# A change to a kernel

A Trainium2 kernel in raw Bass for eight cores. Each change is traced through the code before it is run; then its result is given, and at the end why.

## The inputs

From the reference program:

~~~python
D_MODEL = 2048
BATCH = 4
SEQ = 2048
DEPTH = 1
DEC_BATCH = 128
DEC_SEQ = 8
N_META = 16
SSD_HEADS = 32
SSD_HEAD_DIM = 64
SSD_D_INNER = SSD_HEADS * SSD_HEAD_DIM
SSD_GROUPS = 2
SSD_STATE = 128
SSD_CONV = 4
SSD_CONV_DIM = SSD_D_INNER + 2 * SSD_GROUPS * SSD_STATE
ML_HEADS = 8
ML_QK_DIM = 128
ML_V_DIM = 256
ML_D_INNER = ML_HEADS * ML_V_DIM
MIX_WIDTH = SSD_D_INNER + ML_D_INNER
D_FF = 5632
FFN_CONV = 3
CHUNK = 128
EPS = 1e-6
IN_SIZES = [SSD_D_INNER,
            SSD_CONV_DIM,
            SSD_HEADS,
            ML_HEADS * ML_QK_DIM,
            ML_HEADS * ML_QK_DIM,
            ML_D_INNER,
            ML_HEADS,
            ML_HEADS,
            ML_D_INNER]
IN_COLS = int(sum(IN_SIZES))
IN_SPLITS = [int(s) for s in np.cumsum(IN_SIZES)[:-1]]
def setup_inputs(seed: int = 0) -> dict:
    key = jax.random.key(seed)
    ks = jax.random.split(key, 32)
    f32 = jnp.float32
    nrm = lambda kk, shape, s: jax.random.normal(kk, shape, f32) * s
    dt0 = jnp.exp(jax.random.uniform(ks[16], (DEPTH, SSD_HEADS), f32, math.log(1e-3), math.log(1e-1)))
    return {
        "x_prompt": nrm(ks[0], (BATCH, SEQ, D_MODEL), 1.0),
        "x_sample": nrm(ks[1], (DEC_BATCH, DEC_SEQ, D_MODEL), 1.0),
        "state_ssd_conv": nrm(ks[2], (DEPTH, DEC_BATCH, SSD_CONV - 1, SSD_CONV_DIM), 1.0),
        "state_ssd": nrm(ks[3], (DEPTH, DEC_BATCH, SSD_HEADS, SSD_HEAD_DIM, SSD_STATE), 0.1),
        "state_mlstm_C": nrm(ks[4], (DEPTH, DEC_BATCH, ML_HEADS, ML_QK_DIM, ML_V_DIM), 0.1),
        "state_mlstm_n": jnp.abs(nrm(ks[5], (DEPTH, DEC_BATCH, ML_HEADS, ML_QK_DIM), 0.5)),
        "state_mlstm_m": nrm(ks[6], (DEPTH, DEC_BATCH, ML_HEADS), 0.5),
        "state_ffn_conv": nrm(ks[7], (DEPTH, DEC_BATCH, FFN_CONV - 1, 2 * D_FF), 1.0),
        "meta_tokens": nrm(ks[8], (N_META, D_MODEL), 1.0),
        "norm1_w": 1.0 + nrm(ks[9], (DEPTH, D_MODEL), 0.02),
        "w_in": nrm(ks[10], (DEPTH, D_MODEL, IN_COLS), D_MODEL ** -0.5),
        "ssd_conv_w": nrm(ks[11], (DEPTH, SSD_CONV, SSD_CONV_DIM), SSD_CONV ** -0.5),
        "ssd_conv_b": nrm(ks[12], (DEPTH, SSD_CONV_DIM), 0.02),
        "ssd_dt_bias": dt0 + jnp.log(-jnp.expm1(-dt0)),
        "ssd_A_log": jnp.log(jax.random.uniform(ks[13], (DEPTH, SSD_HEADS), f32, 1.0, 16.0)),
        "ssd_D": 1.0 + nrm(ks[14], (DEPTH, SSD_HEADS), 0.02),
        "ssd_norm_w": 1.0 + nrm(ks[15], (DEPTH, SSD_D_INNER), 0.02),
        "ml_i_bias": nrm(ks[17], (DEPTH, ML_HEADS), 0.1) - 1.0,
        "ml_f_bias": jax.random.uniform(ks[18], (DEPTH, ML_HEADS), f32, 3.0, 6.0),
        "ml_norm_w": 1.0 + nrm(ks[19], (DEPTH, ML_D_INNER), 0.02),
        "w_out": nrm(ks[20], (DEPTH, MIX_WIDTH, D_MODEL), MIX_WIDTH ** -0.5),
        "norm2_w": 1.0 + nrm(ks[21], (DEPTH, D_MODEL), 0.02),
        "w_up": nrm(ks[22], (DEPTH, D_MODEL, 2 * D_FF), D_MODEL ** -0.5),
        "ffn_conv_w": nrm(ks[23], (DEPTH, FFN_CONV, 2 * D_FF), FFN_CONV ** -0.5),
        "ffn_conv_b": nrm(ks[24], (DEPTH, 2 * D_FF), 0.02),
        "w_down": nrm(ks[25], (DEPTH, D_FF, D_MODEL), D_FF ** -0.5),
        "final_norm_w": 1.0 + nrm(ks[26], (D_MODEL,), 0.02),
    }
~~~

## The kernel

This version passes the check below. Parts that the changes do not touch are left out, as marked.

~~~python
import contextlib
import numpy as np
import concourse.bass as bass
import concourse.mybir as mybir
from concourse.bass_utils import run_bass_kernel_spmd
F32 = mybir.dt.float32
BF16 = mybir.dt.bfloat16
AF = mybir.ActivationFunctionType
ALU = mybir.AluOpType
AX = mybir.AxisListType
D = 2048
KC = 16
# ... lines 13 to 15 left out
EPS = 1e-6
# ... lines 17 to 19 left out
CF, LF = 9, 114
# ... lines 21 to 26 left out
LT = [LF] * 9 + [128]
# ... lines 28 to 64 left out
for n_, (name_, _) in enumerate(UNITS):
# ... lines 66 to 69 left out
    def __init__(self, at, by=1):
        self.at = at
# ... lines 72 to 103 left out
    st = []
# ... lines 105 to 119 left out
ORDER = [9] + list(range(9))
PREVC = {c: p for p, c in zip(ORDER, ORDER[1:])}
# ... lines 122 to 125 left out
QKV_STEPS = merge([("qk", n, h) for n in range(QK_SEGS) for h in range(2)] + halves("v", 40), QKV_SIDE)
O_STEPS = merge(halves("o", 40),
                [("ml", 9), ("cl", 0), ("cl", 1), ("kt", 9), ("kq", 9, 0), ("kq", 9, 1), ("sn0",), ("mp", 0, 0), ("mp", 0, 1)] +
# ... lines 129 to 138 stand in the diff
def build_nc(at):
    nc = bass.Bass("TRN2", target_bir_lowering=False)
    def din(name, shape, dt=F32):
# ... lines 142 to 161 left out
    with es:
        es.enter_context(nc.allow_non_contiguous_dma(reason="small strided state layouts"))
        def sb(name, shape, dt=F32):
            return es.enter_context(nc.sbuf_tensor(name, list(shape), dt))
        PS = es.enter_context(nc.psum_tensor("ps", [128, 4096], F32))
        def bank(i, n=1):
            return PS[:, i * 512:(i + n) * 512]
        def bankb(i):
            return PS[:, i * 512:(i + 1) * 512].bitcast(BF16)
# ... lines 171 to 177 stand in the diff
        rden = sb("rden", [128, 4, 8]); rsm = sb("rsm", [128, 2])
        AB = 197120
        arena = sb("arena", [128, AB // 2], BF16)
        def vb(off, n):
            assert off % 4 == 0 and off + 2 * n <= AB, (off, n)
            return arena[:, off // 2:off // 2 + n]
# ... lines 184 to 188 left out
        sel2, selT = cf[:, CF_SEL:CF_SEL + 16], cf[0:16, CF_SELT:CF_SELT + 128]
        identb, neg0, neg2 = cb[:, CB_ID:CB_ID + 128], cb[:, CB_N0:CB_N0 + 128], cb[:, CB_N2:CB_N2 + 128]
        onesb, sel2b, sel3 = cb[:, CB_ONE:CB_ONE + 1], cb[:, CB_SEL2:CB_SEL2 + 16], cb[:, CB_SEL3:CB_SEL3 + 32]
# ... lines 192 to 202 left out
        GT0 = R3 + 46160
# ... lines 204 to 208 left out
        sk = vf(GT0 + 7040, 80).rearrange("p (c h) -> p c h", c=10)
        thr = vf(GT0 + 7360, 80).rearrange("p (c h) -> p c h", c=10)
        decm = vf(GT0 + 7680, 72).rearrange("p (c h) -> p c h", c=9)
# ... lines 212 to 214 left out
        Sst, Sb, Cst = vf(SB0, 2048), vb(SB0 + 8192, 2048), vf(SB0 + 12288, 2048)
        WK = SB0 + 20480
# ... lines 217 to 249 left out
        o_ = [WK]
        def f4(n):
            v = vf(o_[0], n)
            o_[0] += 4 * n
            return v
        def f2(n):
            v = vb(o_[0], n)
            o_[0] += 2 * n
            return v
# ... lines 259 to 269 left out
        o_[0] = zst_base
# ... lines 271 to 274 left out
        etmp = [f4(512) for _ in range(2)]
        dtmp = vf(et_off, 1024)
        MT = [f2(512) for _ in range(2)]
        zs = f4(2048)
        snw = f4(2048)
        ybf = xtail
        assert o_[0] <= END, (o_[0], END)
# ... lines 282 to 293 stand in the diff
        CSb2 = vf(o_[0], 2048)
        v_c = [f2(2048), v_c1]
        yml = f2(2048)
        ml_base = o_[0]
        mnw = f4(2048)
        ob = [f4(512) for _ in range(5)]
        qm = [vb(R3 + 36928 + 4608 + 2048 * i, 1024).rearrange("p (h t) -> p h t", h=8) for i in range(2)]
        CSb = [f4(2048), f4(2048), CSb2]
        ks = [vb(SB0 + 4096, 1024), vb(SB0 + 10240, 1024)]
        assert o_[0] <= END, (o_[0], END)
# ... lines 304 to 310 stand in the diff
        hm = [vf(R3 + 36928 + 4616 * j, T) for j in range(16)]
        sq2, acc2 = vf(R3 + 36928 + 4616 * 16, T), vf(R3 + 36928 + 4616 * 17, T)
        xn2 = ygM
        gT = vb(R3, 44 * TY).rearrange("p (k t) -> p k t", k=44)
# ... lines 315 to 326 left out
        s_pe = sem("pe_done"); s_act = sem("act_done"); s_dve = sem("dve_done"); s_pool = sem("pool_done")
# ... lines 328 to 344 left out
        n_SSi, n_SSo, n_CSi, n_CSo = ([[Count(at, 16) for _ in range(2)] for _ in range(3)] for _ in range(4))
        n_zst, n_ob = ([Count(at, 16) for _ in range(n)] for n in (4, 5))
        n_qk, n_og = ([Count(at, 16) for _ in range(2)] for _ in range(2))
        n_hm, n_hmo, n_h2 = ([Count(at, 16) for _ in range(4)] for _ in range(3))
        def h64(ap):
            return ap.rearrange("p (h q) -> p h q", q=64)
        def chunk(c):
# ... lines 352 to 357 stand in the diff
            return LX[i - 9], xnT[:, :, OX[i - 9]:OX[i - 9] + LX[i - 9]]
        def xin_v(i):
            L = nm_src(i)[0]
# ... lines 361 to 365 left out
        def pe_prog(e):
# ... lines 367 to 582 left out
            for st in QKV_STEPS:
# ... lines 584 to 615 left out
                elif st[0] == "bt":
                    c = st[1]
                    L, off, _, _ = chunk(c)
                    if c != 9:
# ... lines 620 to 623 left out
                        e.wait_ge(s_act, at["exp", PREVC[c], 7])
# ... lines 625 to 627 left out
                elif st[0] == "yi":
                    c, hf = st[1:]
                    L, off, _, _ = chunk(c)
                    if hf == 0:
                        e.wait_ge(s_dve, at["yadd", PREVC[c], 1])
# ... lines 633 to 639 left out
                elif st[0] == "b":
                    c, hq = st[1:]
                    L, off, neg, _ = chunk(c)
# ... lines 643 to 696 left out
            def kq(c, hf, b):
                L, _, _, _ = chunk(c)
# ... lines 699 to 701 left out
                m.then_inc(s_pe, pe("kq", c, hf))
            def kt(c):
# ... lines 704 to 706 left out
                m.then_inc(s_pe, pe("kt", c))
            for st in O_STEPS:
# ... lines 709 to 716 left out
                elif st[0] == "kt":
                    e.wait_ge(s_qk[1], at["qk_in", 9])
                    kt(9)
                elif st[0] == "kq":
                    kq(9, st[2], 2 + st[2])
# ... lines 722 to 734 stand in the diff
                    if i == 0:
                        e.wait_ge(s_dve, at["qmks", q])
                    if i % 2 == 0:
                        e.wait_ge(s_act, at["Cscs", q, hf])
                        for h in range(4 * hf, 4 * hf + 4):
                            e.matmul(bank(2 + h // 2)[:, (h % 2) * 256:(h % 2) * 256 + 256], lhsT=qm[q % 2][:, h, :], rhs=Csc[hf][:, (h % 4) * 256:(h % 4) * 256 + 256],
                                     start=False, stop=q == 15 and h % 2 == 1)
                            m = e.matmul(bank(6)[:, h:h + 1], lhsT=qm[q % 2][:, h, :], rhs=nscs[:, q, h:h + 1], start=False, stop=q == 15 and h == 7)
                        m.then_inc(s_pe, pe("nums", q, hf))
# ... lines 744 to 753 left out
            for st in P1_STEPS:
# ... lines 755 to 767 left out
                        m.then_inc(s_pe, pe("p1", n))
                        if sg == 2:
                            at["w_used", ("p", j)] = pe.n
# ... lines 771 to 792 stand in the diff
                    L = LT[c]
                    e.wait_ge(s_dve, at["WT", c, hf])
                    e.wait_ge(s_act, at["Csc", c, hf])
# ... lines 796 to 813 stand in the diff
                    L = LT[c]
                    if i:
                        e.wait_ge(s_dve, at["C_add", c, i - 1])
                    elif c:
# ... lines 818 to 824 stand in the diff
            e.wait_ge(s_dve, at["C_add", 8, 3])
            e.wait_ge(s_dve, at["yml", 8, 1])
            for j in range(16):
                if j >= 2:
                    e.wait_ge(s_dve, at["hm", j - 2])
                chan_block("p", 16 + j, 0, ygM, SEG_T, 3 * (j % 2), ("p2", j))
# ... lines 831 to 836 left out
            for j in range(44):
                for gv in range(2):
                    b0 = 3 * ((gv + 1) % 2)
# ... lines 840 to 848 left out
            for j in range(16):
                b0 = 3 * (j % 2)
                if j >= 2:
                    e.wait_ge(s_dve, at["h2", j - 2])
                for kc in range(44):
# ... lines 854 to 859 left out
                    if i % 16 == 15:
                        m.then_inc(s_pe, pe("w_used", ("dn", i // 16)))
# ... lines 862 to 868 left out
        def act_prog(e):
            def own():
                e.wait_ge(s_act, act.n)
            def nm_sq(i):
# ... lines 873 to 878 left out
                e.activation(out=sq_v(i), in_=xin_v(i), func=AF.Square).then_inc(s_act, act("nm_sq", i))
            def nm_rt(i):
# ... lines 881 to 885 left out
                e.activation(out=rbt[i % 2][:, 0:L], in_=bank(b)[:, 0:L], func=AF.Sqrt, bias=EPS).then_inc(s_act, act("nm_rt", i))
            def soft(tag, g, L, n):
# ... lines 888 to 890 left out
                e.activation(out=g["T1"][0:L, 0:n], in_=g["T1"][0:L, 0:n], func=AF.Ln, bias=1.0).then_inc(s_act, act("l1", tag))
# ... lines 892 to 903 left out
            for blk in range(19):
                if blk < 18:
# ... lines 906 to 909 left out
                    e.activation(out=cbufP[i][:, 3:3 + PT], in_=bank(3 * i, 3)[:, 0:PT], func=AF.Copy).then_inc(s_act, act("pconv_in", blk))
                    own()
                    e.activation(out=caccP[i][:, 0:PT], in_=cbufP[i][:, 3:3 + PT], func=AF.Identity, bias=cbi[:, blk:blk + 1], scale=cw[:, blk, 3:4]).then_inc(s_act, act("ptap", blk))
# ... lines 913 to 916 left out
            for st in PK_STEPS:
                if st[0] == "pxt":
# ... lines 919 to 922 left out
                    e.activation(out=x_tokp[0:LP, hf * 1024:hf * 1024 + 1024], in_=bankb(6)[0:LP, :], func=AF.Copy).then_inc(s_act, act("px_tok", c, hf))
                elif st[0] == "pbt":
# ... lines 925 to 928 left out
                    e.activation(out=B_tokp[0:LP, :], in_=bankb(6)[0:LP, 0:256], func=AF.Copy).then_inc(s_act, act("pB_tok", c))
            e.wait_ge(s_pe, at["psu", 8])
            e.wait_ge(s_dve, at["kst", 17])
            e.activation(out=Sst, in_=bank(2, 4), func=AF.Copy).then_inc(s_act, act())
            own()
            e.activation(out=Sb, in_=Sst, func=AF.Copy).then_inc(s_act, act("S_pre"))
            at["Sb", 0, 0] = at["Sb", 0, 1] = act.n
            def C_pre(cbk):
                e.wait_ge(s_pe, at["pC", 9 * cbk + 8])
                e.activation(out=Cst[:, cbk * 512:cbk * 512 + 512], in_=bank(6 + cbk % 2), func=AF.Copy).then_inc(s_act, act("C_pre", cbk))
            for st in PV_STEPS:
# ... lines 940 to 943 left out
                else:
# ... lines 945 to 948 left out
                    e.activation(out=vst[n % 3][0:LP, :], in_=bank(n % 2)[0:LP, :], func=AF.Copy).then_inc(s_act, act("vst", n))
# ... lines 950 to 955 left out
            for tag, g, L, cs, NC in (("f", gF, LF, slice(0, 9), 9), ("s", gS, 128, slice(9, 10), 1)):
# ... lines 957 to 960 left out
                e.activation(out=ecum[0:L, cs, :], in_=Wv[0:L, :, 0:32], func=AF.Exp).then_inc(s_act, act())
# ... lines 962 to 977 left out
            for blk in range(21):
                if blk < 20:
# ... lines 980 to 990 left out
                    e.activation(out=cacc[i][:, 0:CW1 - 3], in_=cb_[:, 3:CW1], func=AF.Identity, bias=cbi[:, blk:blk + 1], scale=cw[:, blk, 3:4]).then_inc(s_act, act("tap", blk))
# ... lines 992 to 998 left out
            def x_tok_ev(c, hf, b):
                L = LT[c]
                e.wait_ge(s_pe, at["xt", c, hf])
                if c != 9 and hf == 0:
                    e.wait_ge(s_pe, at["py", PREVC[c], 7])
                    e.wait_ge(s_dve, at["dadd", PREVC[c]])
                    e.wait_ge(s_dve, at["xtail", PREVC[c]])
                e.activation(out=x_tok[0:L, hf * 1024:hf * 1024 + 1024], in_=bankb(b)[0:L, :], func=AF.Copy).then_inc(s_act, act("x_tok", c, hf))
            def B_tok_ev(c, b):
# ... lines 1008 to 1013 left out
                e.activation(out=B_tok[0:L, :], in_=bankb(b)[0:L, 0:256], func=AF.Copy).then_inc(s_act, act("B_tok", c))
            own()
            for st in Z_STEPS:
# ... lines 1017 to 1032 left out
                elif st[0] == "sp":
# ... lines 1034 to 1037 left out
                    e.activation(out=Sbs[hf], in_=SS[q % 3][:, hf * 1024:hf * 1024 + 1024], func=AF.Copy).then_inc(s_act, act("Sbs", q, hf))
# ... lines 1039 to 1043 left out
            for st in QKV_STEPS:
                if st[0] in ("qk", "v"):
# ... lines 1046 to 1052 left out
                    if st[0] == "qk":
                        w_ = QKSEG[n % 3][1]
                        e.activation(out=qst[m % 3][:, 0:w_], in_=bank(n % 3)[:, 0:w_], func=AF.Copy).then_inc(s_act, act("qk_ev", n))
                    else:
                        L = LT[n % 10]
                        e.activation(out=qst[m % 3][0:L, :], in_=bank(n % 3)[0:L, :], func=AF.Copy).then_inc(s_act, act("v_ev", n))
                elif st[0] == "xt":
                    x_tok_ev(st[1], st[2], 7)
                elif st[0] == "bt":
                    c = st[1]
                    L = LT[c]
                    if c != 9:
                        B_tok_ev(c, 7)
                        e.wait_ge(s_dve, at["mt", PREVC[c], 7])
                    e.wait_ge(s_pe, at["CB", c])
                    e.activation(out=CBs[0:L, :, 0:L], in_=bank(3)[0:L, 0:256].rearrange("p (g t) -> p g t", g=2)[:, :, 0:L], func=AF.Copy).then_inc(s_act, act("CB_sb", c))
# ... lines 1069 to 1077 left out
                elif st[0] == "su" and st[1] < 8:
# ... lines 1079 to 1081 left out
                    e.activation(out=Sb[:, hf * 1024:hf * 1024 + 1024], in_=Sst[:, hf * 1024:hf * 1024 + 1024], func=AF.Copy).then_inc(s_act, act("Sb", c + 1, hf))
                elif st[0] == "g":
# ... lines 1084 to 1087 left out
                    e.activation(out=zs[0:L, :], in_=y[0:L, :], func=AF.Square, accum_out=ssqS[0:L, c:c + 1]).then_inc(s_act, act())
                    own()
                    if c != 9:
                        e.wait_ge(s_dve, at["ybf", PREVC[c]])
                    e.activation(out=rsm[0:L, 0:1], in_=ssqS[0:L, c:c + 1], func=AF.Sqrt, bias=EPS, scale=1.0 / D).then_inc(s_act, act("ssqS", c))
                elif st[0] == "yt":
# ... lines 1094 to 1096 left out
                    e.activation(out=ygS[:, hf * 8:hf * 8 + 8, off:off + L], in_=bankb(7).rearrange("p (j t) -> p j t", j=8)[:, :, 0:L], func=AF.Copy).then_inc(s_act, act("ygT", c, hf))
# ... lines 1098 to 1102 left out
            for st in O_STEPS:
                if st[0] == "o":
# ... lines 1105 to 1111 left out
                    e.activation(out=ob[n % 5][0:L, :], in_=bank(n % 2)[0:L, :], func=AF.Tanh, scale=0.5).then_inc(s_act, act("o_ev", n))
                    if n >= 2:
                        og_store(n - 2)
                elif st[0] == "mp":
                    q, hf = st[1:]
                    e.wait_ge(s_CSi[q % 3][hf], at["CS_in", q, hf])
                    if q:
                        e.wait_ge(s_pe, at["nums", q - 1, hf])
                    else:
                        e.wait_ge(s_dve, at["nnew"])
                    for j in range(4):
                        h = 4 * hf + j
                        m = e.activation(out=Csc[hf][:, j * 256:j * 256 + 256], in_=CSb[q % 3][:, h * 256:h * 256 + 256], func=AF.Copy, scale=decms[:, h, q:q + 1])
                    m.then_inc(s_act, act("Cscs", q, hf))
            og_store(38)
# ... lines 1127 to 1140 stand in the diff
                for hf in range(2):
                    e.wait_ge(s_CSo[i][hf], at["CS_out", (15, 13, 14)[i], hf])
            for st in P1_STEPS:
                if st[0] == "sfin":
                    e.wait_ge(s_pe, at["nums", 15, 1])
# ... lines 1146 to 1157 stand in the diff
                    sq_heads(c, hf, 4)
                    rt_heads(c, hf)
                elif st[0] in ("yn", "sy"):
                    c, hf = (9, st[1]) if st[0] == "sy" else st[1:]
                    L, off = LT[c], OT[c]
                    e.wait_ge(s_pe, at["yn", c, hf])
                    e.activation(out=ygM[:, hf * 8:hf * 8 + 8, off:off + L], in_=bankb(7).rearrange("p (j t) -> p j t", j=8)[:, :, 0:L], func=AF.Copy).then_inc(s_act, act("ygM", c, hf))
            for j in range(16):
# ... lines 1166 to 1168 left out
                e.activation(out=sq2, in_=hm[j], func=AF.Square).then_inc(s_act, act("sq2", j))
            e.wait_ge(s_pe, at["n2"])
            e.activation(out=acc2, in_=bank(0, 3)[:, 0:T], func=AF.Sqrt, bias=EPS).then_inc(s_act, act("r2"))
# ... lines 1172 to 1174 left out
            for j in range(44):
                for gv in range(2):
# ... lines 1177 to 1184 left out
                    e.activation(out=cb_[:, 0:FT], in_=ps[:, 0:FT], func=AF.Copy).then_inc(s_act, act())
                    e.activation(out=cbs[:, :, 2:10], in_=pss, func=AF.Copy).then_inc(s_act, act())
                    e.wait_ge(s_fh[(j // 4) % 3], at["fh_in", j // 4])
                    e.activation(out=cbs[:, :, 0:2], in_=fhv, func=AF.Copy).then_inc(s_act, act())
                    e.activation(out=pff[:, jj, :], in_=ps[:, FT - 2:FT], func=AF.Copy).then_inc(s_act, act())
                    own()
                    e.activation(out=fhv, in_=pss[:, :, 6:8], func=AF.Copy).then_inc(s_act, act("up_in", j, gv))
                    e.activation(out=ac[:, 0:CW2 - 2], in_=cb_[:, 2:CW2], func=AF.Identity, bias=fbi[:, jj:jj + 1], scale=fw[:, jj, 2:3]).then_inc(s_act, act("ftap", j, gv))
                e.wait_ge(s_dve, at["fconv", j, 0])
                e.activation(out=caf[0][:, 0:CW2 - 2], in_=caf[0][:, 0:CW2 - 2], func=AF.Silu).then_inc(s_act, act("g_silu", j))
            for j in range(16):
                for si, (o, n) in enumerate(SEG_Y):
# ... lines 1197 to 1199 left out
                    e.activation(out=sqf, in_=h2[j][:, o:o + n], func=AF.Square).then_inc(s_act, act("sqf", j, si))
            for si, (o, n) in enumerate(SEG_Y):
                e.wait_ge(s_pe, at["nf", si])
                e.activation(out=accf[:, o:o + n], in_=bank(si)[:, 0:n], func=AF.Sqrt, bias=EPS).then_inc(s_act, act("rf", si))
        def dve_prog(e):
            def own():
                e.wait_ge(s_dve, dve.n)
            def tt(out, a, b, op, *ev):
                return e.tensor_tensor(out=out, in0=a, in1=b, op=op).then_inc(s_dve, dve(*ev))
            def stt(out, a, s, b, op0, op1, *ev):
                return e.scalar_tensor_tensor(out=out, in0=a, scalar=s, in1=b, op0=op0, op1=op1).then_inc(s_dve, dve(*ev))
            def copy(out, a, *ev):
                return e.tensor_copy(out=out, in_=a).then_inc(s_dve, dve(*ev))
            def recip(out, a, *ev):
                return e.reciprocal(out=out, in_=a).then_inc(s_dve, dve(*ev))
            def nm(i):
# ... lines 1216 to 1218 left out
                if i >= 9:
                    if i >= 11:
                        e.wait_ge(s_pe, at["nm_ps", i - 2])
                    e.tensor_reduce(out=sst[i % 2][:, 0:L], in_=sq_v(i).rearrange("p k t -> p t k"), axis=AX.X, op=ALU.add).then_inc(s_dve, dve("nm_red", i))
# ... lines 1223 to 1284 left out
            e.tensor_scalar(out=gP["SK"][0:LP, :], in0=gP["SK"][0:LP, :], scalar1=QKS, scalar2=None, op0=ALU.mult).then_inc(s_dve, dve("sk", "p"))
# ... lines 1286 to 1327 left out
            for tag, g, L, NC in (("f", gF, LF, 9), ("s", gS, 128, 1)):
                def v3(ap, w, L=L, NC=NC):
                    return ap[0:L, 0:w * NC].rearrange("p (c h) -> p c h", c=NC)
                cs = slice(0, 9) if tag == "f" else slice(9, 10)
# ... lines 1332 to 1394 left out
            for tag, g, L, cs, NC in (("f", gF, LF, slice(0, 9), 9), ("s", gS, 128, slice(9, 10), 1)):
# ... lines 1396 to 1399 left out
                e.wait_ge(s_act, at["sk", tag])
                e.tensor_scalar(out=sk[0:L, cs, :], in0=sk[0:L, cs, :], scalar1=QKS, scalar2=None, op0=ALU.mult).then_inc(s_dve, dve("gates_done"))
# ... lines 1402 to 1411 left out
            for st in Z_STEPS:
# ... lines 1413 to 1418 left out
                elif st[0] == "sp":
                    q, hf = st[1:]
                    r = q % 2
                    if hf == 0:
# ... lines 1423 to 1428 left out
                        e.tensor_scalar(out=Bm[r], in0=B_tok[:, :], scalar1=sel2[:, q:q + 1], scalar2=None, op0=ALU.mult).then_inc(s_dve, dve("CmBm", q))
# ... lines 1430 to 1456 left out
            for st in QKV_STEPS:
# ... lines 1458 to 1470 left out
                elif st[0] == "b":
                    c, hq = st[1:]
                    L = LT[c]
                    if hq == 1 and c != 9:
                        e.wait_ge(s_pe, at["yt", PREVC[c], 1])
# ... lines 1476 to 1497 left out
                elif st[0] == "g":
# ... lines 1499 to 1504 left out
                    recip(rsm[0:L, 1:2], rsm[0:L, 0:1])
# ... lines 1506 to 1508 left out
                    else:
                        e.wait_ge(s_pe, at["su", c, 1])
                    stt(ybf[0:L, :], y[0:L, :], rsm[0:L, 1:2], snw[0:L, :], ALU.mult, ALU.mult, "ybf", c)
# ... lines 1512 to 1525 stand in the diff
                    if hf == 0:
                        continue
                    cbk, c = n // 10, n % 10
                    L = LT[c]
# ... lines 1530 to 1539 left out
                elif st[0] == "sn0":
# ... lines 1541 to 1546 left out
                    copy(nscs[:, :, :], nnew[:, :, :])
                    own()
                    tt(nnew[:, :, :], nnew[:, :, :], nupd[:, :].rearrange("p (h s) -> p s h", h=8), ALU.add, "nnew")
                elif st[0] == "mp" and st[2] == 0:
                    q, r = st[1], st[1] % 2
                    if q >= 2:
# ... lines 1553 to 1559 stand in the diff
                        e.wait_ge(s_CSi[q % 3][i // 2], at["CS_in", q, i // 2])
                    e.wait_ge(s_act, at["Cscs", q, i // 2])
                    e.wait_ge(s_pe, at["cus", q, i])
                    for j in range(2):
# ... lines 1564 to 1584 stand in the diff
                    if c != 9:
                        e.wait_ge(s_pe, at["yn", PREVC[c], 1])
                for j in range(4):
                    h = 4 * hf + j
                    stt(yml[0:L, h * 256:(h + 1) * 256], bank(b0 + j // 2)[0:L, (j % 2) * 256:(j % 2) * 256 + 256], f_[:, j:j + 1], og[c % 2][0:L, h * 256:(h + 1) * 256],
                        ALU.mult, ALU.mult, "yml", c, hf)
            for st in P1_STEPS:
                if st[0] == "p1":
# ... lines 1593 to 1596 left out
                    o, w_ = QKSEG[sg]
                    e.wait_ge(s_pe, at["p1", n])
                    e.wait_ge(s_xr[j % 3], at["xr_in", j])
# ... lines 1600 to 1640 stand in the diff
                tt(hm[j], hm[j], bank(3 * (j % 2), 3)[:, 0:T], ALU.add, "hm", j)
                e.wait_ge(s_act, at["sq2", j])
                own()
                if j == 0:
                    copy(acc2, sq2, "acc2", j)
                else:
                    tt(acc2, acc2, sq2, ALU.add, "acc2", j)
# ... lines 1648 to 1668 left out
            for j in range(16):
                e.wait_ge(s_pe, at["dn", j])
# ... lines 1671 to 1687 left out
        def pool_prog(e):
# ... lines 1689 to 1691 left out
            e.memset(ssqM[:], 0.0).then_inc(s_pool, pool("zeroed"))
# ... lines 1693 to 1697 left out
        def sp_prog(e):
# ... lines 1699 to 1748 left out
            for st in QKV_STEPS:
# ... lines 1750 to 1762 left out
                elif st[0] == "b" and st[2] == 0 and st[1] != 9:
                    e.wait_ge(s_act, at["ssqS", PREVC[st[1]]])
# ... lines 1765 to 1774 left out
            def ml_load(c):
                r = c % 2
                L, o = LT[c], OT[c]
                e.dma_start(out=qc[r][:, :, 0:L], in_=qks[0, :, :, o:o + L]).then_inc(s_qk[r], n_qk[r]())
                e.dma_start(out=kc_[r][:, :, 0:L], in_=qks[1, :, :, o:o + L]).then_inc(s_qk[r], n_qk[r]())
                for r0, r1 in cut(L):
                    e.dma_start(out=v_c[r][r0:r1, :], in_=vsp[c, r0:r1, :]).then_inc(s_qk[r], n_qk[r]("qk_in", c))
# ... lines 1782 to 1809 left out
            def xr_load(j):
                if j >= 3:
                    e.wait_ge(s_h1[j % 3], at["h1_out", j - 3])
                e.dma_start(out=h1b[j % 3], in_=xres[j]).then_inc(s_xr[j % 3], n_xr[j % 3]("xr_in", j))
            for st in P1_STEPS:
# ... lines 1815 to 1818 left out
                elif st[0] == "ml":
                    c = st[1]
                    if c == 1:
                        e.wait_ge(s_dve, at["yml", 9, 1])
                        e.wait_ge(s_pe, at["cus", 15, 3])
                    elif c:
                        e.wait_ge(s_dve, at["yml", c - 2, 1])
                        e.wait_ge(s_pe, at["cu", c - 2, 3])
                    ml_load(c)
                    og_load(c)
                elif st[0] == "p1" and st[2] and st[1] % 3 == 2:
# ... lines 1830 to 1837 stand in the diff
            e.wait_ge(s_pe, at["yn", 8, 1])
            e.wait_ge(s_pst, at["p_C"])
            for i in range(3):
                e.wait_ge(s_h1[i], at["h1_out", 15 - (15 - i) % 3])
# ... lines 1842 to 1887 left out
        for _ in range(3):
# ... lines 1889 to 1903 left out
def weight_map(w):
# ... lines 1905 to 1920 left out
    dn = chan_units(w_dn)
# ... lines 1922 to 1959 left out
    for L in lens:
# ... lines 1961 to 1994 left out
        st = {k: w[k][0, sl] for k in ("state_ssd_conv", "state_ssd", "state_mlstm_C", "state_mlstm_n", "state_mlstm_m", "state_ffn_conv")}
# ... lines 1996 to 2020 left out
~~~

## The check

Each version is built for the chip and then run in the instruction-level simulator with its race detector on. The run must end, and the outputs must be finite and agree with the reference within bounds. A version can fail by a data race, a semaphore race, a deadlock, NaN or inf, wrong values, a read of memory that it has not written, or a refusal by the build. The simulator fills memory that was never written with NaN and refuses most reads of bytes that still belong to an earlier tile.

## Change 1, to the kernel above

~~~diff
--- before.py
+++ after.py
@@ -129,10 +129,12 @@
                 [s for q in range(16) for s in ([("ms", q, 0), ("ms", q, 1)] + ([("mp", q + 1, 0)] if q < 15 else []) + [("ms", q, 2), ("ms", q, 3)] +
                                                 ([("mp", q + 1, 1)] if q < 15 else []))])
 def ml_steps(c):
-    st = [("ml", c + 1)] if c < 8 else []
-    st += [("kt", c), ("kq", c, 0), ("cd", c), ("kq", c, 1), ("nu", c, 0), ("cu", c, 0), ("cu", c, 1), ("nu", c, 1), ("cu", c, 2), ("cu", c, 3)]
+    def nxt(*st):
+        return [st] if c < 8 else []
+    st = nxt("ml", c + 1) + [("nu", c, 0), ("cu", c, 0), ("cu", c, 1)] + nxt("kt", c + 1) + [("ho", c, 0)] + nxt("cs", c + 1, 0)
+    st += [("nu", c, 1)] + nxt("kq", c + 1, 0) + [("cu", c, 2), ("cu", c, 3)] + nxt("kq", c + 1, 1) + [("ho", c, 1)] + nxt("cs", c + 1, 1)
     return st + [("yn", c, 0), ("yn", c, 1)]
-P1_SIDE = [("sfin",), ("sy", 0), ("sy", 1)]
+P1_SIDE = [("sfin",), ("cs", 0, 0), ("cs", 0, 1), ("sy", 0), ("sy", 1), ("kt", 0), ("kq", 0, 0), ("kq", 0, 1)]
 for c_ in range(9):
     P1_SIDE += ml_steps(c_)
 P1_STEPS = [("og", 9), ("ml", 0)] + merge([("p1", n, h) for n in range(48) for h in range(2)], P1_SIDE)
@@ -171,7 +173,7 @@
         cf = sb("cfs", [128, CF_N]); cb = sb("cbs", [128, CB_N], BF16); pp = sb("pps", [128, PP_N])
         gw = sb("gw", [128, KC, 48], BF16)
         halo_s = sb("halo_s", [128, 20, 16, 3]); pcv = sb("pcv", [128, 20, 3]); pff = sb("pff", [128, 88, 2])
-        nst = sb("nst", [128, 8]); nsf = sb("nsf", [128, 8]); nsc = sb("nsc", [128, 8], BF16)
+        nst = sb("nst", [128, 8]); nsf = sb("nsf", [128, 8]); nsc = sb("nsc", [128, 2, 8], BF16)
         nall = sb("nall", [128, 16, 8]); nnew = sb("nnew", [128, 16, 8]); nscs = sb("nscs", [128, 16, 8], BF16)
         mall = sb("mall", [8, 16]); mnew = sb("mnew", [8, 16])
         mrow = sb("mrow", [128, 8])[:, :]; ssqS = sb("ssqS", [128, 16]); ssqM = sb("ssqM", [128, 10, 8])
@@ -282,12 +284,12 @@
         o_[0] = R3 + 36928
         Csc = [f2(1024) for _ in range(2)]
         nupd = f4(128)
-        assert o_[0] <= GT0
+        ksal1, WT1 = vb(o_[0], 1024), vb(o_[0] + 2048, 1024)
+        assert o_[0] + 4096 <= GT0
         o_[0] = SB0
         qc = [f2(1024).rearrange("p (h t) -> p h t", h=8) for _ in range(2)]
         kc_ = [f2(1024).rearrange("p (h t) -> p h t", h=8) for _ in range(2)]
-        ksal = f2(1024)
-        WT = f2(1024)
+        ksal, WT = ([f2(1024), v] for v in (ksal1, WT1))
         assert o_[0] <= SB0 + 12288
         o_[0] = WK
         v_c1 = f2(2048)
@@ -304,7 +306,7 @@
         o_[0] = ml_base
         og = [f4(2048) for _ in range(2)]
         h1b = [f4(1154) for _ in range(3)]
-        jk = f4(256)
+        jk = [f4(256) for _ in range(4)]
         assert o_[0] <= END, (o_[0], END)
         ygS = XT
         ygM = vb(0, 16 * T).rearrange("p (b t) -> p b t", b=16)
@@ -352,6 +354,8 @@
             return LT[c], OT[c], (neg2 if c == 9 else neg0), (U2 if c == 9 else U0)
         def cut(L):
             return [(0, 112), (112, L)] if L == LF else [(0, L)]
+        def par(c):
+            return 0 if c == 9 else c % 2
         def nm_src(i):
             if i < 9:
                 return LP, xnP[:, :, LP * i:LP * i + LP]
@@ -722,13 +726,13 @@
                 elif st[0] == "sn0":
                     e.wait_ge(s_dve, at["ksal", 9])
                     for h in range(8):
-                        m = e.matmul(bank(7)[:, h * 16:h * 16 + 16], lhsT=ksal[:, h * 128:(h + 1) * 128], rhs=sel2b, start=True, stop=True)
+                        m = e.matmul(bank(7)[:, h * 16:h * 16 + 16], lhsT=ksal[0][:, h * 128:(h + 1) * 128], rhs=sel2b, start=True, stop=True)
                     m.then_inc(s_pe, pe("nups"))
                     e.wait_ge(s_dve, at["WT", 9, 1])
                     for h in range(8):
-                        e.matmul(bank(2 + h // 2)[:, (h % 2) * 256:(h % 2) * 256 + 256], lhsT=WT[:, h * 128:(h + 1) * 128], rhs=v_c[1][:, h * 256:(h + 1) * 256],
+                        e.matmul(bank(2 + h // 2)[:, (h % 2) * 256:(h % 2) * 256 + 256], lhsT=WT[0][:, h * 128:(h + 1) * 128], rhs=v_c[1][:, h * 256:(h + 1) * 256],
                                  start=h % 2 == 0, stop=False)
-                        e.matmul(bank(6)[:, h:h + 1], lhsT=WT[:, h * 128:(h + 1) * 128], rhs=onesb, start=h == 0, stop=False)
+                        e.matmul(bank(6)[:, h:h + 1], lhsT=WT[0][:, h * 128:(h + 1) * 128], rhs=onesb, start=h == 0, stop=False)
                 elif st[0] == "ms":
                     q, i = st[1:]
                     hf = i // 2
@@ -771,22 +775,24 @@
                 elif st[0] in ("sy", "yn"):
                     c, hf = (9, st[1]) if st[0] == "sy" else st[1:]
                     L = LT[c]
-                    e.wait_ge(s_dve, at["yml", c, 1])
+                    e.wait_ge(s_dve, at["yml", c, hf])
                     if hf:
                         e.wait_ge(s_act, at["ygM", c, 0])
+                    elif c == 8:
+                        e.wait_ge(s_act, at["ygM", 7, 1])
                     elif c != 9:
-                        e.wait_ge(s_dve, at["ksal", c])
+                        e.wait_ge(s_dve, at["ksal", c + 1])
                     for j in range(8):
                         m = e.transpose(bankb(7)[:, j * 128:j * 128 + L], yml[0:L, (hf * 8 + j) * 128:(hf * 8 + j) * 128 + 128], identb[0:L, 0:L])
                     m.then_inc(s_pe, pe("yn", c, hf))
                 elif st[0] == "kt":
                     c = st[1]
                     e.wait_ge(s_qk[c % 2], at["qk_in", c])
-                    e.wait_ge(s_act, at["ygM", PREVC[c], 1])
+                    e.wait_ge(s_act, at["ygM", c - 1 if c else 9, 1] if c < 2 else at["ygM", c - 2, 1])
                     kt(c)
                 elif st[0] == "kq":
                     c, hf = st[1:]
-                    e.wait_ge(s_dve, at["WT", c, 0] if hf else at["yml", PREVC[c], 1])
+                    e.wait_ge(s_dve, at["WT", c, 0] if hf else at["WT", c - 1, 1] if c else at["yml", 9, 1])
                     kq(c, hf, 3)
                 elif st[0] == "nu":
                     c, hf = st[1:]
@@ -796,18 +802,18 @@
                     e.wait_ge(s_dve, at["nsc", c])
                     if hf:
                         e.wait_ge(s_dve, at["yml", c, 0])
-                        e.wait_ge(s_act, at["ssqM", c, 0])
                     else:
+                        e.wait_ge(s_dve, at["yml", PREVC[c], 1])
                         e.wait_ge(s_dve, at["ksal", c])
                         for h in range(8):
-                            e.matmul(bank(6)[:, 8 + h:9 + h], lhsT=ksal[0:L, h * 128:(h + 1) * 128], rhs=onesb[0:L, :], start=True, stop=True)
+                            e.matmul(bank(6)[:, 8 + h:9 + h], lhsT=ksal[par(c)][0:L, h * 128:(h + 1) * 128], rhs=onesb[0:L, :], start=True, stop=True)
                     for j in range(4):
                         h = 4 * hf + j
                         np_ = bank(4 + j // 2)[0:L, (j % 2) * 256:(j % 2) * 256 + 256]
-                        e.matmul(np_, lhsT=WT[0:L, h * L:h * L + L], rhs=v_c[c % 2][0:L, h * 256:(h + 1) * 256], start=j % 2 == 0, stop=False)
+                        e.matmul(np_, lhsT=WT[par(c)][0:L, h * L:h * L + L], rhs=v_c[c % 2][0:L, h * 256:(h + 1) * 256], start=j % 2 == 0, stop=False)
                         e.matmul(np_, lhsT=qc[c % 2][:, h, 0:L], rhs=Csc[hf][:, j * 256:j * 256 + 256], start=False, stop=j % 2 == 1)
-                        e.matmul(bank(6)[0:L, h:h + 1], lhsT=WT[0:L, h * L:h * L + L], rhs=onesb[0:L, :], start=True, stop=False)
-                        m = e.matmul(bank(6)[0:L, h:h + 1], lhsT=qc[c % 2][:, h, 0:L], rhs=nsc[:, h:h + 1], start=False, stop=True)
+                        e.matmul(bank(6)[0:L, h:h + 1], lhsT=WT[par(c)][0:L, h * L:h * L + L], rhs=onesb[0:L, :], start=True, stop=False)
+                        m = e.matmul(bank(6)[0:L, h:h + 1], lhsT=qc[c % 2][:, h, 0:L], rhs=nsc[:, c % 2, h:h + 1], start=False, stop=True)
                     m.then_inc(s_pe, pe("nu", c, hf))
                 elif st[0] == "cu":
                     c, i = st[1:]
@@ -818,7 +824,7 @@
                         e.wait_ge(s_dve, at["C_add", c - 1, 3])
                     for j in range(2):
                         h = 2 * i + j
-                        m = e.matmul(bank(2)[:, j * 256:j * 256 + 256], lhsT=ksal[0:L, h * 128:(h + 1) * 128], rhs=v_c[c % 2][0:L, h * 256:(h + 1) * 256], start=True, stop=True)
+                        m = e.matmul(bank(2)[:, j * 256:j * 256 + 256], lhsT=ksal[par(c)][0:L, h * 128:(h + 1) * 128], rhs=v_c[c % 2][0:L, h * 256:(h + 1) * 256], start=True, stop=True)
                     m.then_inc(s_pe, pe("cu", c, i))
             e.wait_ge(s_dve, at["h1", 47])
             e.wait_ge(s_act, at["ygM", 8, 1])
@@ -1127,14 +1133,17 @@
             og_store(39)
             def sq_heads(c, hf, b0):
                 L = LT[c]
+                own()
                 for j in range(4):
-                    own()
-                    m = e.activation(out=jk[0:L, :], in_=bank(b0 + j // 2)[0:L, (j % 2) * 256:(j % 2) * 256 + 256], func=AF.Square, accum_out=ssqM[0:L, c, 4 * hf + j:4 * hf + j + 1])
-                    m.then_inc(s_act, act("ssqM", c, hf))
+                    m = e.activation(out=jk[j][0:L, :], in_=bank(b0 + j // 2)[0:L, (j % 2) * 256:(j % 2) * 256 + 256], func=AF.Square, accum_out=ssqM[0:L, c, 4 * hf + j:4 * hf + j + 1])
+                m.then_inc(s_act, act("ssqM", c, hf))
             def rt_heads(c, hf):
                 L = LT[c]
                 e.wait_ge(s_dve, at["rin", c, hf])
-                e.activation(out=rden[0:L, 2, 4 * hf:4 * hf + 4], in_=rden[0:L, 2, 4 * hf:4 * hf + 4], func=AF.Sqrt, scale=1.0 / 256).then_inc(s_act, act("rt", c, hf))
+                own()
+                for j in range(4 * hf, 4 * hf + 4):
+                    m = e.activation(out=rden[0:L, 0, j:j + 1], in_=ssqM[0:L, c, j:j + 1], func=AF.Sqrt, scale=1.0 / 256, bias=rden[0:L, 2, j:j + 1])
+                m.then_inc(s_act, act("rt", c, hf))
             for i in range(5):
                 e.wait_ge(s_ob[i], at["og_st", 35 + i])
             for i in range(3):
@@ -1146,12 +1155,15 @@
                     for hf in range(2):
                         sq_heads(9, hf, 2 + 2 * hf)
                         rt_heads(9, hf)
-                elif st[0] == "cd":
-                    c = st[1]
-                    for hf in range(2):
-                        e.wait_ge(s_dve, at["cdec", c])
-                        e.wait_ge(s_pe, at["nu", c - 1, hf] if c else at["nums", 15, hf])
-                        e.activation(out=Csc[hf], in_=Cst[:, hf * 1024:hf * 1024 + 1024], func=AF.Copy).then_inc(s_act, act("Csc", c, hf))
+                elif st[0] == "cs":
+                    c, hf = st[1:]
+                    e.wait_ge(s_pe, at["nu", c - 1, hf] if c else at["nums", 15, hf])
+                    if c:
+                        e.wait_ge(s_dve, at["C_add", c - 1, 2 * hf + 1])
+                    for j in range(4):
+                        h = 4 * hf + j
+                        m = e.activation(out=Csc[hf][:, j * 256:j * 256 + 256], in_=Cst[:, h * 256:h * 256 + 256], func=AF.Copy, scale=decm[:, c, h:h + 1])
+                    m.then_inc(s_act, act("Csc", c, hf))
                 elif st[0] == "nu":
                     c, hf = st[1:]
                     e.wait_ge(s_pe, at["nu", c, hf])
@@ -1512,14 +1524,14 @@
             def ksal_of(c):
                 L = LT[c]
                 e.wait_ge(s_pe, at["kt", c])
-                tt(ksal[0:L, :].rearrange("p (h d) -> p h d", h=8), bankb(7)[0:L, :].rearrange("p (h d) -> p h d", h=8), sk[0:L, c, :].unsqueeze(2).to_broadcast([L, 8, 128]),
+                tt(ksal[par(c)][0:L, :].rearrange("p (h d) -> p h d", h=8), bankb(7)[0:L, :].rearrange("p (h d) -> p h d", h=8), sk[0:L, c, :].unsqueeze(2).to_broadcast([L, 8, 128]),
                    ALU.mult, "ksal", c)
             def WT_of(c, hf, b):
                 L, _, _, U = chunk(c)
                 e.wait_ge(s_pe, at["kq", c, hf])
                 for j in range(4):
                     h = 4 * hf + j
-                    stt(WT[0:L, h * L:h * L + L], bank(b)[0:L, j * L:j * L + L], sk[0:L, c, h:h + 1], U[0:L, 0:L], ALU.mult, ALU.mult, "WT", c, hf)
+                    stt(WT[par(c)][0:L, h * L:h * L + L], bank(b)[0:L, j * L:j * L + L], sk[0:L, c, h:h + 1], U[0:L, 0:L], ALU.mult, ALU.mult, "WT", c, hf)
             for st in O_STEPS:
                 if st[0] == "o":
                     n, hf = st[1:]
@@ -1553,7 +1565,7 @@
                         e.wait_ge(s_pe, at["cus", q - 2, 3])
                         e.memset(qm[r][:, :, 8 * (q - 2):8 * (q - 2) + 8], 0.0).then_inc(s_dve, dve())
                     copy(qm[r][:, :, 8 * q:8 * q + 8], qc[1][:, :, 8 * q:8 * q + 8])
-                    e.tensor_scalar(out=ks[r], in0=ksal[:, :], scalar1=sel2[:, q:q + 1], scalar2=None, op0=ALU.mult).then_inc(s_dve, dve("qmks", q))
+                    e.tensor_scalar(out=ks[r], in0=ksal[0][:, :], scalar1=sel2[:, q:q + 1], scalar2=None, op0=ALU.mult).then_inc(s_dve, dve("qmks", q))
                 elif st[0] == "ms":
                     q, i = st[1:]
                     if i % 2 == 0:
@@ -1564,21 +1576,19 @@
                         h = 2 * i + j
                         v = CSb[q % 3][:, h * 256:h * 256 + 256]
                         stt(v, v, decms[:, h, q:q + 1], bank(7)[:, j * 256:j * 256 + 256], ALU.mult, ALU.add, "cadd", q, i)
+            def head_den(c, hf):
+                L = LT[c]
+                dn, ad, t_ = bank(6)[0:L, 4 * hf:4 * hf + 4], rden[0:L, 1, 4 * hf:4 * hf + 4], rden[0:L, 2, 4 * hf:4 * hf + 4]
+                stt(ad, dn, -1.0, thr[0:L, c, 4 * hf:4 * hf + 4], ALU.mult, ALU.max)
+                own()
+                tt(ad, ad, dn, ALU.max)
+                own()
+                stt(t_, ad, EPS, ad, ALU.mult, ALU.mult, "rin", c, hf)
             def head_out(c, hf, b0):
                 L = LT[c]
-                dn, ad, t_, f_ = (rden[0:L, i, 4 * hf:4 * hf + 4] for i in range(4))
-                copy(dn, bank(6)[0:L, 4 * hf:4 * hf + 4])
-                own()
-                stt(ad, dn, -1.0, dn, ALU.mult, ALU.max)
-                own()
-                tt(ad, ad, thr[0:L, c, 4 * hf:4 * hf + 4], ALU.max)
-                own()
-                stt(t_, ad, 256.0 * EPS, ad, ALU.mult, ALU.mult)
-                own()
-                e.wait_ge(s_act, at["ssqM", c, hf])
-                tt(t_, t_, ssqM[0:L, c, 4 * hf:4 * hf + 4], ALU.add, "rin", c, hf)
+                f_ = rden[0:L, 3, 4 * hf:4 * hf + 4]
                 e.wait_ge(s_act, at["rt", c, hf])
-                recip(f_, t_)
+                recip(f_, rden[0:L, 0, 4 * hf:4 * hf + 4])
                 own()
                 if hf == 0:
                     e.wait_ge(s_og[c % 2], at["og_in", c])
@@ -1600,41 +1610,46 @@
                     v = h1b[j % 3][:, o:o + w_]
                     tt(v, v, bank(n % 2)[:, 0:w_], ALU.add, "h1", n)
                 elif st[0] == "sfin":
+                    for hf in range(2):
+                        e.wait_ge(s_pe, at["nums", 15, hf])
+                        head_den(9, hf)
                     head_out(9, 0, 2)
                     head_out(9, 1, 4)
                 elif st[0] == "kt":
                     c = st[1]
-                    if c:
-                        e.wait_ge(s_pe, at["cu", c - 1, 3])
+                    if c >= 2:
+                        e.wait_ge(s_pe, at["cu", c - 2, 3])
+                    elif c == 1:
+                        e.wait_ge(s_pe, at["nums", 15, 1])
                     ksal_of(c)
                 elif st[0] == "kq":
                     c, hf = st[1:]
-                    if hf == 0 and c:
-                        e.wait_ge(s_pe, at["nu", c - 1, 1])
+                    if hf == 0 and c >= 2:
+                        e.wait_ge(s_pe, at["nu", c - 2, 1])
                     WT_of(c, hf, 3)
-                elif st[0] == "cd":
+                elif st[0] == "cs" and st[2] == 0:
                     c = st[1]
                     own()
-                    v = Cst[:, :].rearrange("p (h v) -> p h v", h=8)
-                    tt(v, v, decm[:, c, :].unsqueeze(2).to_broadcast([128, 8, 256]), ALU.mult, "cdec", c)
+                    if c >= 2:
+                        e.wait_ge(s_pe, at["nu", c - 2, 1])
                     tt(nsf[:], nst[:], decm[:, c, :], ALU.mult)
-                    own()
-                    if c:
-                        e.wait_ge(s_pe, at["nu", c - 1, 1])
-                    copy(nsc[:], nsf[:], "nsc", c)
+                    tt(nsc[:, c % 2, :], nst[:], decm[:, c, :], ALU.mult, "nsc", c)
                 elif st[0] == "nu":
                     c, hf = st[1:]
                     e.wait_ge(s_pe, at["nu", c, hf])
                     if hf == 0:
                         tt(nst[:], nsf[:], bank(6)[:, 8:16], ALU.add, "n_new", c)
-                    head_out(c, hf, 4)
+                    head_den(c, hf)
+                elif st[0] == "ho":
+                    head_out(st[1], st[2], 4)
                 elif st[0] == "cu":
                     c, i = st[1:]
-                    v = Cst[:, i * 512:i * 512 + 512]
                     e.wait_ge(s_pe, at["cu", c, i])
                     e.wait_ge(s_act, at["Csc", c, i // 2])
-                    own()
-                    tt(v, v, bank(2), ALU.add, "C_add", c, i)
+                    for j in range(2):
+                        h = 2 * i + j
+                        v = Cst[:, h * 256:h * 256 + 256]
+                        stt(v, v, decm[:, c, h:h + 1], bank(2)[:, j * 256:j * 256 + 256], ALU.mult, ALU.add, "C_add", c, i)
             for j in range(16):
                 e.wait_ge(s_pe, at["p2", j])
                 e.wait_ge(s_hm[j % 4], at["hm_in", j])
@@ -1830,8 +1845,8 @@
                     j = st[1] // 3
                     e.wait_ge(s_dve, at["h1", 3 * j + 2])
                     e.dma_start(out=h1s[j], in_=h1b[j % 3]).then_inc(s_h1[j % 3], n_h1[j % 3]("h1_out", j))
-                    if j + 3 < 16:
-                        xr_load(j + 3)
+                    if 1 <= j < 14:
+                        xr_load(j + 2)
             e.wait_ge(s_dve, at["C_add", 8, 3])
             e.dma_start(out=p_C, in_=Cst).then_inc(s_pst, n_pst("p_C"))
             e.dma_start(out=p_n, in_=nst[:]).then_inc(s_out, n_out())
~~~

### Trace

1. Diff in order.
- `ml_steps`, `P1_SIDE`: the work on chunk c+1 (`kt`, `kq`, `cs`) moves into chunk c's list; new `ho` step; `cd` goes.
- `nsc` gains a dimension of 2.
- `ksal`, `WT` become pairs; `ksal1` and `WT1` sit at `R3 + 36928 + 4608` and 2048 bytes further.
- `jk` becomes four buffers.
- `par(c)`: 0 for chunk 9, else c % 2.
- PE: `sn0`, `yn`, `kt`, `kq`, `nu`, `cu` get new slots and new waits on `s_act`, `s_dve`; banks 2 to 7.
- ACT: `sq_heads`, `rt_heads` rewritten; `cd` becomes `cs`, scaling `Cst` by `decm` into `Csc`.
- DVE: `ksal_of`, `WT_of`, `head_den`, `head_out`, `kt`, `kq`, `cs`, `nu`, `ho`, `cu`.
- SP: `xr_load(j + 2)` for 1 <= j < 14.

2. Step lists by hand. `P1_SIDE` begins `sfin, cs 0 0, cs 0 1, sy 0, sy 1, kt 0, kq 0 0, kq 0 1`. Then `ml_steps(0)`: `ml 1, nu 0 0, cu 0 0, cu 0 1, kt 1, ho 0 0, cs 1 0, nu 0 1, kq 1 0, cu 0 2, cu 0 3, kq 1 1, ho 0 1, cs 1 1, yn 0 0, yn 0 1`. A middle chunk c = 4 has the same shape with `kt 5` before `yn 4`. For c = 8 every `nxt` is empty. `merge` interleaves the `p1` entries; its body is left out, but PE, ACT, DVE and SP each walk the single list `P1_STEPS`. On PE, `kt 1` therefore comes before `yn 0 0`.

3. New slots: who used those bytes? `qm[0]` is at `R3 + 36928 + 4608` and `qm[1]` at 2048 bytes more. `Csc` takes 4096 and `nupd` 512, so `ksal1` is exactly `qm[0]` and `WT1` exactly `qm[1]`. The first write of `ksal[1]` is `kt 1` on DVE, after `e.wait_ge(s_pe, at["nums", 15, 1])`, the last PE reader of `qm`. The end is `R3 + 36928 + 8704 = R3 + 45632`, 528 bytes under `GT0`, so the assert holds. `ksal[0]` and `WT[0]` keep their addresses. `WT[0]` is still `ks[1]`; `kq 0 0` on PE follows `cus 15`, and the Trainium skill's TensorE page has matmuls complete in program order, so DVE's wait on `kq` covers it.

4. `jk` grows by 3072 bytes against `END`, whose value is left out; the sum cannot be formed. The four buffers let the four Squares run without an `own()` between them: they write different `jk[j]` and different `ssqM` columns. One `own()` precedes them, and `rt_heads` has another before it reads `ssqM`. That closes.

5. `head_den` reads bank 6 directly on DVE. Could PE write bank 6 meanwhile? `nu c 1` waits `yml c 0`, which DVE produces after `head_den(c, 0)`; `nu c+1 0` waits `yml c 1`. For chunk 9 the wait on `nums 15` is added in `sfin`. `rin` is read as the bias by the Sqrt after `e.wait_ge(s_dve, at["rin", c, hf])`, and the value sqrt(ssq/256 + EPS·ad²) is the old one divided by a common factor of 16 in neither place: the old form was sqrt((ssq + 256·EPS·ad²)/256), which is equal.

6. `Csc` and `Cst`. ACT's `cs c+1 0` waits `nu c 0` (last reader of `Csc[0]`) and `C_add c 1` (heads 0 to 3 updated). DVE's `cu c+1 0` overwrites `Cst` only after `Csc c+1 0`. The old scaling of `Cst` by `decm` now sits in the `stt` for `C_add`. The state is counted once per chunk. `nsc[:, c % 2, :]` is rewritten after `nu c-2 1`. These close.

7. Bank 7 is shared by `kt` (read by DVE as `ksal`) and `yn` (read by ACT as `ygM`). The `kt` wait is `at["ygM", c - 1 if c else 9, 1] if c < 2 else at["ygM", c - 2, 1]`. Values: c = 0 gives `ygM 9 1`, whose `sy 1` stands earlier in the list. c = 2 gives `ygM 0 1`, whose `yn 0 1` ends `ml_steps(0)`, before `kt 2`. c = 5 gives `ygM 3 1`, also earlier. c = 8 gives `ygM 6 1`, earlier.

8. c = 1 gives c - 1 = 0, so `ygM 0 1`. Does that event come before `kt 1`? It is incremented by ACT in the `yn 0 1` step, after `e.wait_ge(s_pe, at["yn", c, hf])` with c = 0, hf = 1. The PE transposes of `yn 0 1` stand at the end of `ml_steps(0)`, while `kt 1` is its fifth entry. PE therefore waits at `kt 1` for an ACT increment that needs a later PE instruction.

9. Can the count be reached otherwise? `s_act` is a running count, so other ACT increments would have to climb to the same number. ACT runs its own list in order: after `nu 0 0` and `cs 1 0` comes `nu 0 1`, which waits PE's `nu 0 1`. That stands after `kt 1` on PE. ACT stops there, several increments below `ygM 0 1`. DVE also stops, at `kt 1`, in `ksal_of` on `at["kt", 1]`. No other queue increments `s_act` in the printed lines. The circle is PE `kt 1`, ACT `nu 0 1`/`yn 0 1`, PE `nu 0 1`/`yn 0 1`.

10. Remaining waits. `yn c 0` for c = 0 to 7 waits `ksal c+1`, produced at `kt c+1` earlier in the list; c = 8 waits `ygM 7 1`. `kq 1 0` waits `WT 0 1`, produced earlier, protecting bank 3. `cu` on bank 2 keeps the chain through `C_add`. SP's `xr_load(3)` to `xr_load(15)` come at j = 1 to 13, each after its own `h1_out` wait inside `xr_load`. None of these fails.

11. Weighing: accesses before `kt 1` all close on printed waits, so no race is expected ahead of the stop. The wait on `ygM 0 1` in front of `kt 1` cannot be met on any schedule. The forecast is a deadlock in phase 1, in the first chunk, with PE, ACT and DVE waiting on each other.

Verdict before the run: it deadlocks (chance of passing: 3 in 100).

### Result

The version deadlocked.

~~~text
DeadlockException: Deadlock detected!
simulate(): machine quiescent with 5 timeline(s) still parked — deadlock:
  Core 0: PE waits for ACT, ACT waits for PE.
  Core 0: PE is stuck at I-9421 (EventSemaphore, just before kernel.py:710): act_done (Sem101) is 763 and must be >= 768. ACT I-20926 (Activation, kernel.py:1138) would add 1, but comes 5 instructions after I-20921, where ACT is stuck; 706 more instructions would add to it.
  Core 0: ACT is stuck at I-20921 (EventSemaphore, just before kernel.py:1138): pe_done (Sem100) is 855 and must be >= 858. PE I-9429 (Matmult, kernel.py:710) would add 1, but comes 8 instructions after I-9421, where PE is stuck; 300 more instructions would add to it.
  Core 0: PL is stuck at I-26505 (EventSemaphore, just before kernel.py:1712): pe_done (Sem100) is 855 and must be >= 859. PE I-9429 (Matmult, kernel.py:710) would add 1, but comes 8 instructions after I-9421, where PE is stuck; 300 more instructions would add to it.
  Core 0: SP is stuck at I-27422 (EventSemaphore, just before kernel.py:1847): dve_done (Sem102) is 943 and must be >= 956. DVE I-24560 (TensorTensor, kernel.py:1220) would add 1, but comes 1 instruction after I-24559, where DVE is stuck; 808 more instructions would add to it.
  Core 0: DVE is stuck at I-24559 (EventSemaphore, just before kernel.py:1220): pe_done (Sem100) is 855 and must be >= 856. PE I-9429 (Matmult, kernel.py:710) would add 1, but comes 8 instructions after I-9421, where PE is stuck; 300 more instructions would add to it.
~~~

## Trying a fix

Steps 8 and 9 found it: PE's `kt 1` wait is `ygM 0 1` (768), with ACT at 763; ACT needs `pe_done` 858, DVE needs 856. Bank 7's last user there is `kt 0`, covered by `nu 0 0`'s `ksal 0` wait, so `ygM 9 1` suffices.

~~~diff
--- before.py
+++ after.py
@@ -789,5 +789,5 @@
                     c = st[1]
                     e.wait_ge(s_qk[c % 2], at["qk_in", c])
-                    e.wait_ge(s_act, at["ygM", c - 1 if c else 9, 1] if c < 2 else at["ygM", c - 2, 1])
+                    e.wait_ge(s_act, at["ygM", c - 2 if c >= 2 else 9, 1])
                     kt(c)
                 elif st[0] == "kq":
~~~

For `kt 1` the wait now names an event earlier in every list, and `ksal 0` already protects bank 7 through `nu 0 0`. From `kt 2` on, `ygM c-2 1` is the latest read of bank 7. The risk is a race that the stop hid, in the paired `ksal` and `WT`, bank 6 or `Csc`. Their printed waits close on a recount. No space changes, and the build already passed its asserts. A pass is likely. Chance of passing: 88 in 100.

The patched version passed the check.

The run confirms that the circle at `kt 1` is gone and that the simulator finds no second fault; the patched version was not run on a chip. The patch cures the fault. For c = 1 its wait repeats the one made at `kt 0` and adds no order, so bank 7 rests on the `ksal 0` wait in `nu 0 0`. No overlap is given up. Moving `kt 1` behind `yn 0 1` would not by itself be a fix: PE's `yn 0 0` waits for `ksal 1`, which DVE makes only after `kt 1`.

## Why change 1 failed

The deciding rule, that a wait may only name an event some queue can reach first, comes from the code and the message. Before the change `yn` of the previous chunk preceded `kt c` on PE, so `ygM` of `PREVC[c]` was reachable. A chip (not run) would hang too; the Trainium skill's page on debugging hangs names unsatisfiable semaphore waits as a cause.

The trace in hindsight. The forecast was right. Step 8 decided it, by placing `kt 1` fifth and `yn 0 1` last in `ml_steps(0)`, and step 9 closed the circle; both hold. Step 11 overstates DVE's part: DVE waits for PE, but neither PE nor ACT is stopped on DVE, and the circle is PE and ACT alone. Step 4's space sum against `END` and step 2's `merge` rested on left-out lines; the build accepted the space. The patched version, which keeps the other changes, agrees with the trace where it closed its other doubts, in the simulator only.

To carry over. When software pipelining moves one step of the next iteration ahead of a step of the current one, evaluate each moved wait's index for the first iterations and check that the named event can be reached without a later step of the waiting queue, as it can where the producing step still stands earlier in the same step list and can itself be reached; a special case such as `c < 2` deserves its own trip.
